# A change to a kernel

A Trainium2 kernel in Tile for eight cores. Each change is traced through the code before it is run; then its result is given, and at the end why.

## The inputs

From the reference program:

~~~python
D_MODEL = 1024
BATCH = 1
SEQ = 512
DEPTH = 2
DEC_BATCH = 1
DEC_SEQ = 512
PAST_LEN = 128
N_MIXERS = 2
N_A_LAYERS = (DEPTH + 1) // 2
N_B_LAYERS = DEPTH // 2
HEAD_DIM = 64
DILATION_PAIRS = ((128, 1), (512, 4), (2048, 16))
N_GROUPS_A = len(DILATION_PAIRS)
HEADS_PER_GROUP = 4
N_HEADS_A = N_GROUPS_A * HEADS_PER_GROUP
ATTN_WIDTH = N_HEADS_A * HEAD_DIM
CHUNK = 128
GATE_WIDTH = D_MODEL
N_SPATIAL_GROUPS = 8
SPATIAL_GROUP_WIDTH = GATE_WIDTH // N_SPATIAL_GROUPS
D_FF = 2816
CONV_WIDTH = 3
EPS = 1e-6
NEG_INF = -1e30
kernel_name = 'hybrid_dilated_attn_chunk_gmlp_encoder'
_drawn_inputs = setup_float32
def setup_float32(seed: int = 0) -> dict:
    key = jax.random.key(0)
    ks = jax.random.split(key, 18)
    f32 = jnp.float32
    def nrm(k, shape, scale):
        return jax.random.normal(k, shape, f32) * scale
    def gain(k, shape):
        return 1.0 + 0.02 * jax.random.normal(k, shape, f32)
    return {
        'x_prompt': nrm(ks[0], (BATCH, SEQ, D_MODEL), 1.0),
        'x_sample': nrm(ks[1], (DEC_BATCH, DEC_SEQ, D_MODEL), 1.0),
        'attn_norm_g': gain(ks[2], (N_A_LAYERS, D_MODEL)),
        'attn_w_qkv': nrm(ks[3], (N_A_LAYERS, D_MODEL, 3 * ATTN_WIDTH), D_MODEL ** -0.5),
        'attn_q_norm_g': gain(ks[4], (N_A_LAYERS, HEAD_DIM)),
        'attn_k_norm_g': gain(ks[5], (N_A_LAYERS, HEAD_DIM)),
        'attn_w_o': nrm(ks[6], (N_A_LAYERS, ATTN_WIDTH, D_MODEL), ATTN_WIDTH ** -0.5),
        'gmlp_norm_g': gain(ks[7], (N_B_LAYERS, D_MODEL)),
        'gmlp_w_in': nrm(ks[8], (N_B_LAYERS, D_MODEL, 2 * GATE_WIDTH), D_MODEL ** -0.5),
        'gmlp_v_norm_g': gain(ks[9], (N_B_LAYERS, GATE_WIDTH)),
        'gmlp_w_spatial': nrm(ks[10], (N_B_LAYERS, N_SPATIAL_GROUPS, CHUNK, CHUNK), CHUNK ** -0.5),
        'gmlp_b_spatial': gain(ks[11], (N_B_LAYERS, N_SPATIAL_GROUPS, CHUNK)),
        'gmlp_w_out': nrm(ks[12], (N_B_LAYERS, GATE_WIDTH, D_MODEL), GATE_WIDTH ** -0.5),
        'ffn_norm_g': gain(ks[13], (DEPTH, D_MODEL)),
        'ffn_w_up': nrm(ks[14], (DEPTH, D_MODEL, 2 * D_FF), D_MODEL ** -0.5),
        'ffn_conv_w': nrm(ks[15], (DEPTH, CONV_WIDTH, 2 * D_FF), CONV_WIDTH ** -0.5),
        'ffn_conv_b': nrm(ks[16], (DEPTH, 2 * D_FF), 0.02),
        'ffn_w_down': nrm(ks[17], (DEPTH, D_FF, D_MODEL), D_FF ** -0.5),
    }
def setup_float32(seed=0):
    import zlib
    import numpy as np
    out = dict(_drawn_inputs(seed))
    spreads = {}
    factors = {'attn_norm_g': 8.0,
     'attn_q_norm_g': 8.0,
     'attn_k_norm_g': 8.0,
     'gmlp_norm_g': 3.43,
     'gmlp_v_norm_g': 24.827,
     'gmlp_b_spatial': 24.855,
     'ffn_conv_b': 11.968,
     'ffn_norm_g': 8.0}
    for name, (base, spread) in spreads.items():
        noise = np.random.default_rng([zlib.crc32(name.encode()), seed]).standard_normal(out[name].shape)
        drawn = base * np.exp(spread * noise) if base else spread * noise
        out[name] = __import__('jax').numpy.asarray(drawn.astype(out[name].dtype))
    for name, factor in factors.items():
        out[name] = (out[name] * factor).astype(out[name].dtype)
    return out
def setup_inputs():
    return {k: jnp.asarray(v).astype(jnp.bfloat16) for k, v in setup_float32(0).items()}
~~~

## The kernel

This version passes the check below. Parts that the changes do not touch are left out, as marked.

~~~python
import ml_dtypes
import numpy as np
from concourse import bass, mybir
from concourse.kernels.custom_comms.operand import DstId, remote_transfer
from concourse.libnrt import (
    TRN2_NUM_CORES_PER_NODE as NODE,
    PhysicalAddress,
    get_dma_mask_from_physical,
    logical_to_physical_core_id,
)
BF = mybir.dt.bfloat16
F32 = mybir.dt.float32
F16 = mybir.dt.float16
OP = mybir.AluOpType
# ... lines 15 to 17 left out
EPS = 1e-6
# ... lines 19 to 21 left out
def _tables():
# ... lines 23 to 36 left out
    ident = np.eye(128, dtype=np.float32)
    cst = np.concatenate([ident, nd], axis=1).astype(ml_dtypes.bfloat16)
    return cst, sl
def kernel(tc, ins, outs):
    nc = tc.nc
    PE, ACT, DVE, POOL, SP = nc.tensor, nc.scalar, nc.vector, nc.gpsimd, nc.sync
# ... lines 43 to 46 left out
    hh = pid & 1
# ... lines 48 to 51 left out
    with ExitStack() as es:
# ... lines 53 to 56 left out
        def T(shape, dt=BF, name=None, bufs=None, pool=None, tag=None):
            kw = {}
            if bufs is not None:
                kw["bufs"] = bufs
            if tag is not None:
                kw["tag"] = tag
            return (pool or sb).tile(list(shape), dt, name=name, **kw)
        def P1(shape, dt=F32, name="p1"):
            return ps_[0].tile(list(shape), dt, name=name, tag="b1", bufs=p1n[0])
        def warm(n):
            pt = ps_[0].tile([128, 4, 128], F32, name="pwm", tag="wm", bufs=1)
            for _ in range(n):
                PE.matmul(pt[:], ones32[:], ones32[:].unsqueeze(1).to_broadcast([128, 4, 128]), start=True, stop=True)
        def P2(shape, dt=F32, name="p2"):
            return ps_[0].tile(list(shape), dt, name=name, tag="b2", bufs=2)
        oT = T([128, 2, 2, 3, 128], name="oT")
        rcv0 = [T([128, 8, 128], name=f"rcv0_{c}") for c in range(2)]
        rcvg = [T([128, 8, 128], name=f"rcvg_{c}") for c in range(2)]
# ... lines 75 to 78 left out
        finR = T([128, 2, 8, 512], name="finR")
        cst = T([128, 10 * 128], name="cst")
        ident = cst[:, 0:128]
# ... lines 82 to 85 left out
        mhalf = T([128, 24], F32, name="mhalf")
        wsT = T([128, 4, 128], name="wsT")
        gv = T([128, 512], name="gv")
        gcol = T([128, 4, 8], F32, name="gcol")
        qkcol = T([128, 2], F32, name="qkcol")
        bscol = T([128, 4], F32, name="bscol")
        ccol = [T([128, 4, 2, 11], F32, name=f"ccol{l}") for l in range(2)]
        x1T = T([128, 8, 256], name="x1T", tag="x13")
# ... lines 94 to 96 left out
        cc = es.enter_context(
# ... lines 98 to 104 left out
        free_sems = list(cc.sems)
# ... lines 106 to 110 left out
        def xfer(arm, phys, base, dst_rank, src, dst, sem, engines=None):
            pd = phys[base + dst_rank]
# ... lines 113 to 116 left out
            return remote_transfer(
                dst_ids=[DstId(rid=pa.rid, pnc=pa.pnc)],
                dma_engine_mask=m,
                remote_sem=sem.sem,
                src=src,
                dst=dst,
            )
        def send_pair(dst, src):
            sem = free_sems.pop(0)
            for arm, r, base, phys in arms():
                cc.remote_dma_fused([xfer(arm, phys, base, r ^ 1, src, dst, sem)])
            return sem
        order = tc.manual_schedule(engines={ENG.PE, ENG.Activation, ENG.DVE, ENG.Pool, ENG.SP})
        es.enter_context(order)
        ap_ = ExitStack()
        at = ap_.enter_context(tc.sbuf_pool(name="at", bufs=1))
        lp = [at]
        xn = T([128, 4, 1024], name="xn", pool=at)
        wqk = T([128, 8, 6, 64], name="wqk", pool=at)
        wvr = T([128, 8, 3, 64], name="wvr", pool=at)
        wgq = T([128, 8, 384], F16, name="wgq", pool=at)
        wgv = T([128, 8, 192], F16, name="wgv", pool=at)
        wo = T([128, 2, 3, 1024], name="wo", pool=at)
        xT = T([128, 8, 512], name="xT", pool=at)
        xown = T([128, 8, 256], name="xown", pool=at)
        grow = T([8, 4, 128], name="grow", pool=at)
        qkrow = T([2, 64], name="qkrow", pool=at)
        ACT.dma_start(out=cst[:, 0:128], in_=cst_d[:, 0:128])
        with tc.If(pid < 4) as cnd:
            for b in range(4):
                SP.dma_start(out=xn[:, b], in_=ins["x_prompt"][0].rearrange("(p b) d -> p b d", b=4)[:, b])
        with cnd.Else():
            for b in range(4):
                SP.dma_start(out=xn[:, b], in_=ins["x_sample"][0].rearrange("(p b) d -> p b d", b=4)[:, b])
        ACT.dma_start(out=grow[:, 0], in_=ins["attn_norm_g"][0].rearrange("(k p) -> k p", p=128))
        wq_v = ins["attn_w_qkv"][0].rearrange("(k p) (s i d) -> p k s i d", p=128, i=4, d=64)
        for k in range(8):
            SP.dma_start(out=wqk[:, k], in_=wq_v[:, k, 0:6, bass.ds(head, 1), :])
        for j, nm in enumerate(("attn_q_norm_g", "attn_k_norm_g")):
            ACT.dma_start(out=qkrow[j : j + 1, :], in_=ins[nm][0:1, :])
        for k in range(8):
            SP.dma_start(out=wvr[:, k], in_=wq_v[:, k, 6:9, bass.ds(head, 1), :])
        slope = T([128, 3], F32, name="slope", pool=at)
        SP.dma_start(out=slope[:], in_=sl_d[bass.ds(head, 1)][0])
# ... lines 161 to 166 stand in the diff
                SP.dma_start(out=wo[:, j, g], in_=wo_v[:, j, g])
        GROUPS = [(0, 2), (2, 2), (4, 2), (6, 2), (8, 2), (10, 1)]
        def load_up_group(l, gi, gate=None):
            v = ins["ffn_w_up"][l].rearrange("(k p) (s f) -> p k s f", p=128, s=2)
            m0, n = GROUPS[gi]
            pairt = []
            for s in range(2):
                w = T([128, 8, n * 128], name=f"wup{l}_{m0}_{s}", tag="wup", bufs=12)
                if gate is not None:
                    gate.memset(w[:, 0:8:4, 0:1], 0.0)
                for k0 in (0, 4):
                    SP.dma_start(out=w[:, k0 : k0 + 4], in_=v[:, k0 : k0 + 4, s, bass.ds(hh * 1408 + m0 * 128, n * 128)])
# ... lines 179 to 193 stand in the diff
        for l in range(2):
            POOL.memset(halo[l][:], 0.0)
        dummy = T([128, 1], name="dummy")
        DVE.memset(dummy[:], 0.0)
        ACT.activation(dummy[:], dummy[:], AF.Exp)
        warm(12)
        ssx = T([128, 4], F32, name="ssx", pool=at)
        qn = [T([128, 6, 64], F16, name=f"qn{b}", pool=at) for b in range(4)]
        vn_ = [T([128, 192], name=f"v{b}", pool=at) for b in range(4)]
        qkT = T([64, 2, 3, 4, 128], F16, name="qkT", pool=at)
        sums = [T([128, 6], F32, name=f"sums{b}", pool=at) for b in range(4)]
        pws = [T([128, 6], F32, name=f"pws{b}", pool=at) for b in range(4)]
        ee = T([128, 4], F32, name="ee", pool=at)
        vx = T([128, 4], F32, name="vx", pool=at)
        vpw = T([128, 4], F32, name="vpw", pool=at)
# ... lines 209 to 215 stand in the diff
                    DVE.tensor_copy(xTv[:, 0:4, b], pt[:])
                else:
                    ACT.copy(xTv[:, 4:8, b], pt[:])
        def x_square(b):
            jk = xown[:, 4 * (b // 2) : 4 * (b // 2) + 4].rearrange("p a t -> p (a t)")
            ACT.activation(jk, xn[:, b], AF.Square, accum_out=ssx[:, b : b + 1])
        def col_transpose(dst, row, n):
            pt = P1([128, 8], BF, name="pcol")
            cols = row.shape[1]
            PE.transpose(pt[:cols, :n], row, ident[:n, :n])
            DVE.tensor_copy(dst, pt[:cols, :n])
        pq = [None] * 4
        def qk_mm(bs):
            for b in bs:
                pq[b] = P1([128, 6, 64], name=f"pqk{b}") if b < 3 else ps_[0].tile([128, 6, 64], F32, name="pqk3", tag="wm", bufs=1)
            for k in range(8):
                for b in bs:
                    PE.matmul(pq[b][:].rearrange("p a d -> p (a d)"), xTv[:, k, b], wgq[:, k], start=(k == 0), stop=(k == 7))
        def qk_stat(b):
            sq = T([128, 6, 64], F32, name=f"sqq{b}", pool=at, tag="sqq", bufs=2)
# ... lines 236 to 248 stand in the diff
                pv4[0] = P2([128, 4, 256], name="pv4")
            for k in range(8):
                PE.matmul(pv4[0][:, b, 0:192], xTv[:, k, b], wgv[:, k], start=(k == 0), stop=(k == 7))
        def qk_t(b, t):
            pt = P1([64, 3, 128], F16, name=f"pqkT{b}{t}")
            for a in range(3):
                PE.transpose(pt[:, a], qn[b][:, 3 * t + a], ident16[:])
            if t == 0:
                DVE.tensor_scalar(qkT[:, 0, :, b], pt[:], qkcol[0:64, 0:1], None, op0=OP.mult)
            else:
# ... lines 259 to 308 stand in the diff
                POOL.tensor_copy(xown[:, 4 * q : 4 * q + 4, h * 128 : h * 128 + 128], xT[:, 4 * q : 4 * q + 4, bass.ds(bq_g * 256 + h * 128, 128)])
        stage = [T([64, 2, 3, 128], name=f"stage{c}", pool=at) for c in range(2)]
        Pr, Zs, Dz, PTs, Ss = [None] * 4, [None] * 4, [None] * 4, [None] * 4, [None] * 4
        def scores(b):
            S = P2([128, 768], name=f"S{b}")
            parts = [
                (S[:, 0:512], qkT[:, 0, 0, b], qkT[:, 1, 0].rearrange("p a c -> p (a c)"), nd[:, (3 - b) * 128 : (7 - b) * 128]),
                (S[:, 512:640], qkT[:, 0, 1, b], qkT[:, 1, 1, b], nd[:, 7 * 128 : 8 * 128]),
                (S[:, 640:768], qkT[:, 0, 2, b], qkT[:, 1, 2, b], nd[:, 8 * 128 : 9 * 128]),
            ]
            for g, (o, q, k, n) in enumerate(parts):
                PE.matmul(o, dhi[:, g], n, start=True, stop=False)
                PE.matmul(o, q, k, start=False, stop=True)
            Ss[b] = S
        def smax(b):
            S = Ss[b]
            nm = T([128, 1], F32, name=f"nm{b}", pool=at)
            Zs[b] = T([128, 1], F32, name=f"zs{b}", pool=at)
            DVE.tensor_reduce(nm[:], S[:], AX.X, OP.max, negate=True)
            Pr[b] = T([128, 768], name=f"pr{b}", pool=at, tag="pr", bufs=2)
            ACT.activation(Pr[b][:], S[:], AF.Exp, bias=nm[:], scale=1.0, accum_out=Zs[b][:])
        def inv_z(b):
            rz = T([128, 1], F32, name=f"rz{b}", pool=at)
            DVE.reciprocal(rz[:], Zs[b][:])
            Dz[b] = T([128, 128], F16, name=f"dz{b}", pool=at, tag="dz", bufs=2)
            DVE.tensor_scalar(Dz[b][:], ident16[:], rz[:], 32.0, op0=OP.mult, op1=OP.mult)
        def ptr(b):
            pt = [P1([128, 3, 128], name=f"pPT{b}_{e}") for e in range(2)]
            PTs[b] = T([128, 6, 128], name=f"PT{b}", pool=at, tag="PT", bufs=2)
            for j in range(6):
                PE.matmul(pt[j // 3][:, j % 3], Pr[b][:, j * 128 : (j + 1) * 128], Dz[b][:], start=True, stop=True)
            ACT.copy(PTs[b][:, 0:3], pt[0][:])
            DVE.tensor_copy(PTs[b][:, 3:6], pt[1][:])
        def pv(b):
            po = P1([64, 3, 128], name=f"po{b}")
# ... lines 344 to 348 left out
            ACT.copy(o, po[:].rearrange("d g (h u) -> d g h u", h=2))
        def send_o(c):
            sem = free_sems.pop(0)
            for arm, r, base, phys in arms():
                i = r & 3
                ts = []
                for j in range(4):
                    ts.append(
                        xfer(
                            arm, phys, base, (r & 4) + j,
                            stage[c][:, j >> 1],
                            oT[(i % 2) * 64 : (i % 2) * 64 + 64, i // 2, c],
                            sem,
# ... lines 362 to 364 left out
                cc.remote_dma_fused(ts)
            return sem
        pw_ = {}
        xo_v = xown[:].rearrange("p k (u c v) -> p k c u v", c=2, v=2)
        def w_o(c, dh, pool=None):
            pt = P1([128, 4, 128], name=f"pwo{c}{dh}")
            pw_[c, dh] = pt
            for e in range(4):
                d = 4 * dh + e
                for j in range(2):
                    for g in range(3):
                        PE.matmul(
                            pt[:, e], wo[:, j, g, d * 128 : (d + 1) * 128], oT[:, j, c, g],
                            start=(j == 0 and g == 0), stop=False,
                        )
                PE.matmul(pt[:, e].rearrange("p (u v) -> p u v", v=2), ident, xo_v[:, d, c], start=False, stop=True)
        def cat(t, c):
            return t.rearrange("p (u c v) -> p c u v", c=2, v=2)[:, c]
        def x1_out(c, dh, F):
            pt = pw_[c, dh]
# ... lines 385 to 406 stand in the diff
                POOL.tensor_copy(o, x1c.rearrange("p d (u v) -> p d u v", v=2))
        NR = 4
        class Ffn:
            def __init__(self, l, xg, hT, gT, X, wup):
                self.l, self.xg, self.hT, self.gT, self.X, self.wup = l, xg, hT, gT, X, wup
                self.raw, self.yr, self.sqt, self.pn = {}, {}, [None, None], None
            def w_of(self, m, s):
                gi = m // 2
                return self.wup[gi][s], m - GROUPS[gi][0]
            def raw_mm(self, m, cols, new):
                for s in range(2):
                    if new:
                        self.raw[m, s] = P1([128, 256], name=f"pr{self.l}_{m}_{s}")
                    w, mi = self.w_of(m, s)
                    for k in range(8):
                        PE.matmul(
                            cols(self.raw[m, s][:]), w[:, k, mi * 128 : (mi + 1) * 128], cols(self.xg[:, k, 1:257]),
                            start=(k == 0), stop=(k == 7),
                        )
            def raw_save(self, m):
                for s in range(2):
                    y = T([128, 258], name=f"yr{self.l}_{m}_{s}", pool=lp[0], tag=f"yr{m}{s}", bufs=1)
                    POOL.memset(y[:, 0:258:257], 0.0)
                    ACT.copy(y[:, 1:257], self.raw[m, s][:])
                    self.yr[m, s] = y
            def sq_half(self, c, dh):
                if dh == 0:
                    self.sqt[c] = xn[:, c].rearrange("p (k t) -> p k t", k=8)
                return self.sqt[c][:, 4 * dh : 4 * dh + 4]
            def sq(self, c):
                X = self.X[:, :, c * 128 : (c + 1) * 128]
                self.sqt[c] = T([128, 8, 128], name=f"sqf{self.l}{c}", pool=lp[0], tag=f"sq{c}", bufs=1)
                DVE.tensor_tensor(self.sqt[c][:], X, X, op=OP.mult)
# ... lines 440 to 453 left out
            def bcast(self, gate):
# ... lines 455 to 468 left out
                self.sem = free_sems.pop(0)
                for arm, r, base, phys in arms():
                    late = (r >> 1) & 1
                    cc.remote_dma_fused([xfer(arm, phys, base, r ^ 2, edge[:, 0 if late else 1], halo[l][:, 1 if late else 0], self.sem)])
# ... lines 473 to 477 left out
            def halo_in(self):
                cc.wait_inc(self.sem, 16, acquire=[halo[self.l][:]])
# ... lines 480 to 506 left out
            def full(self, m):
                pts = []
                for s in range(2):
                    pt = P1([128, 258], name=f"pu{self.l}_{m}_{s}")
# ... lines 511 to 590 left out
        def partial_out(psum, dh, xprev, rcv, snd, t, c):
            ds_ = slice(4 * dh, 4 * dh + 4)
            ACT.copy(snd[:, ds_], psum[:])
            DVE.tensor_tensor(t[:, ds_], psum[:], xprev[:, ds_, c * 128 : (c + 1) * 128], op=OP.add)
            return send_pair(rcv[:, ds_], snd[:, ds_])
        h0T = T([128, 8, 258], name="h0T", tag="hT")
        xg0 = T([128, 8, 258], name="xg0", tag="xg")
        gT0 = T([128, 11, 256], name="gT0", tag="gT")
        F0 = Ffn(0, xg0, h0T, gT0, x1T, wup0)
        def v_out():
            for b in range(4):
                ACT.activation(vn_[b][:], pv4[0][:, b, 0:192], AF.Copy, scale=vpw[:, b : b + 1])
# ... lines 603 to 622 stand in the diff
        pv(1)
        semA = send_o(0)
        inv_z(2)
        ptr(2)
        pv(2)
        inv_z(3)
        ptr(3)
        pv(3)
# ... lines 631 to 641 stand in the diff
                for s in range(2):
# ... lines 643 to 661 stand in the diff
        win = T([128, 8, 2, 512], name="win", pool=lp[0])
        wout = T([128, 4, 1024], name="wout", pool=lp[0])
        wsn = T([128, 4, 128], name="wsn", pool=lp[0])
        gvr = T([128, 512], name="gvr", pool=lp[0])
        wdn0 = T([128, 11, 1024], name="wdn0", tag="wdn", bufs=1)
        def gate0():
            for gi in range(3, 6):
                wup0.append(load_up_group(0, gi, DVE if gi == 3 else None))
            dv = ins["ffn_w_down"][0].rearrange("(m p) d -> p m d", p=128)
            for m in range(0, 11, 2):
                SP.dma_start(out=wdn0[:, m : min(11, m + 2)], in_=dv[:, m : min(11, m + 2)])
            win_v = ins["gmlp_w_in"][0].rearrange("(k p) (s f) -> p k s f", p=128, s=2)
            for s in (1, 0):
                for k0 in range(0, 8, 2):
                    SP.dma_start(out=win[:, k0 : k0 + 2, s], in_=win_v[:, k0 : k0 + 2, s, bass.ds(hh * 512, 512)])
            SP.dma_start(out=wsn[:], in_=ins["gmlp_w_spatial"][0].rearrange("g p q -> p g q")[:, bass.ds(hh * 4, 4), :])
            SP.dma_start(out=gvr[:], in_=ins["gmlp_v_norm_g"][0:1, bass.ds(hh * 512, 512)].to_broadcast([128, 512]))
        F0.run(cb, gate0)
# ... lines 680 to 710 stand in the diff
        vg = [T([128, 512], name=f"vg{c}", pool=lp[0]) for c in range(2)]
        ssv = [T([128, 1], F32, name=f"ssv{c}", pool=lp[0]) for c in range(2)]
        sqg = [None, None]
        scg = [None, None]
        def resid_in(c, t, rcv, sems_, Xn, xg, gidx):
            for q in range(2):
                ks = slice(4 * q, 4 * q + 4)
                cc.wait_inc(sems_[q], 16, acquire=[rcv[:, ks]])
                DVE.tensor_tensor(Xn[:, ks, c * 128 : (c + 1) * 128], t[:, ks], rcv[:, ks], op=OP.add)
                for k in range(4 * q, 4 * q + 4):
                    src = Xn[:, k, c * 128 : (c + 1) * 128]
                    if k % 2 == 0:
                        ACT.activation(xg[:, k], src, AF.Copy, scale=gcol[:, gidx, k : k + 1])
                    else:
                        DVE.tensor_scalar(xg[:, k], src, gcol[:, gidx, k : k + 1], None, op0=OP.mult)
        def g_in(c):
            resid_in(c, tt[c], rcv0[c], sem0[c], x2T, xgm[c], 1)
# ... lines 728 to 733 stand in the diff
            for k in range(8):
                PE.matmul(pv_[:], xgm[c][:, k], win[:, k, 1], start=(k == 0), stop=(k == 7))
                if k == 4:
                    pss = P1([128, 1], name=f"pssg{c}")
                    for kk in range(8):
                        PE.matmul(pss[:], sqg[c][:, kk], ones1[:], start=(kk == 0), stop=(kk == 7))
            sse = T([128, 1], F32, name=f"sseg{c}", pool=lp[0])
            DVE.tensor_scalar(sse[:], pss[:], 1024 * EPS, 1.0 / 1024, op0=OP.add, op1=OP.mult)
            scg[c] = T([128, 1], F32, name=f"sc{c}", pool=lp[0])
            POOL.tensor_tensor(scg[c][:], sse[:], mhalf[:, 0:1], op=OP.pow)
            ACT.activation(vt[c][:], pv_[:], AF.Gelu_apprx_tanh, scale=scg[c][:])
        def g_u(c):
            pu_ = P1([128, 512], name=f"pgu{c}")
            for k in range(8):
                PE.matmul(pu_[:], xgm[c][:, k], win[:, k, 0], start=(k == 0), stop=(k == 7))
            ACT.activation(ut[c][:], pu_[:], AF.Gelu_apprx_tanh, scale=scg[c][:])
        def v_stat(c):
            DVE.tensor_tensor_reduce(vg[c][:], vt[c][:], vt[c][:], 1.0, 0.0, OP.mult, OP.add, ssv[c][:])
            sem = send_pair(rcvv[c][:], ssv[c][:])
            DVE.tensor_tensor(vg[c][:], vt[c][:], gv[:], op=OP.mult)
            return sem
        def v_norm(c, sem):
            cc.wait_inc(sem, 16, acquire=[rcvv[c][:]])
            st = T([128, 1], F32, name=f"st{c}", pool=lp[0])
            DVE.tensor_scalar(st[:], ssv[c][:], rcvv[c][:], 1024 * EPS, op0=OP.add, op1=OP.add)
            rv = T([128, 1], F32, name=f"rv{c}", pool=lp[0])
            POOL.tensor_tensor(rv[:], st[:], mhalf[:, 0:1], op=OP.pow)
            vq = vt[c]
            DVE.tensor_scalar(vq[:], vg[c][:], rv[:], None, op0=OP.mult)
            return vq
        def g_spatial(c, vq):
            pS = P1([128, 4, 128], name=f"pS{c}")
            y = T([128, 4, 128], name=f"y{c}", pool=lp[0], tag="y", bufs=2)
            for g in range(4):
                PE.matmul(pS[:, g], wsT[:, g], vq[:, g * 128 : (g + 1) * 128], start=True, stop=True)
            for g in range(4):
# ... lines 770 to 785 stand in the diff
                        PE.matmul(po[:, d - 4 * dh], wout[:, g, d * 128 : (d + 1) * 128], yT[:, g], start=(g == 0), stop=(g == 3))
                semg[c][dh] = partial_out(po, dh, x2T, rcvg[c], snd[c], tg[c], c)
# ... lines 788 to 822 stand in the diff
        F1.sq(1)
        F1.pss(0)
        wdn1 = T([128, 11, 1024], name="wdn1", tag="wdn", bufs=1)
        def gate1():
            wup1.append(load_up_group(1, 5, DVE))
            dv = ins["ffn_w_down"][1].rearrange("(m p) d -> p m d", p=128)
            for half, off in ((1, (1 - hh) * 512), (0, hh * 512)):
                for m0 in range(0, 11, 3):
                    m1 = min(11, m0 + 3)
                    SP.dma_start(out=wdn1[:, m0:m1, half * 512 : half * 512 + 512], in_=dv[:, m0:m1, bass.ds(off, 512)])
        F1.run(lambda t: t[:, 128:256], gate1)
        x3own = T([128, 4, 256], name="x3own", pool=lp[0])
# ... lines 835 to 841 stand in the diff
                PE.matmul(po[:], gT1[:, m, cs], wdn1[:, m, 512:1024], start=(m == 0), stop=(m == 10))
# ... lines 843 to 852 stand in the diff
                PE.matmul(pd[:], gT1[:, m, cs], wdn1[:, m, f0:f1], start=(m == 0), stop=(m == 10))
# ... lines 854 to 874 stand in the diff
~~~

## The check

Each version is built for the chip and then run in the instruction-level simulator with its race detector on. The run must end, and the outputs must be finite and agree with the reference within bounds. A version can fail by a data race, a semaphore race, a deadlock, NaN or inf, wrong values, a read of memory that it has not written, or a refusal by the build. The simulator fills memory that was never written with NaN and refuses most reads of bytes that still belong to an earlier tile. Tile gives a tile its slot at its first write; tiles of one tag take their slots in the order in which the code first writes them, while other ready work may be reordered; a deadlock over slots is found when the kernel is built.

## Change 1, to the kernel above

~~~diff
--- before.py
+++ after.py
@@ -161,6 +161,15 @@
         SP.dma_start(out=cst[:, 128:], in_=cst_d[:, 128:])
         SP.dma_start(out=grow[:, 1], in_=ins["gmlp_norm_g"][0].rearrange("(k p) -> k p", p=128))
         SP.dma_start(out=grow[:, 2:4], in_=ins["ffn_norm_g"].rearrange("l (k p) -> k l p", p=128))
+        bsrow = T([4, 128], name="bsrow", pool=at)
+        SP.dma_start(out=bsrow[:], in_=ins["gmlp_b_spatial"][0][bass.ds(hh * 4, 4), :])
+        crow = [T([11, 4, 2, 128], name=f"crow{l}", pool=at) for l in range(2)]
+        for l in range(2):
+            for t in range(3):
+                cv = ins["ffn_conv_w"][l, t].rearrange("(s e m c) -> m s e c", s=2, e=2, m=11)
+                SP.dma_start(out=crow[l][:, t], in_=cv[:, :, bass.ds(hh, 1), :])
+            cv = ins["ffn_conv_b"][l].rearrange("(s e m c) -> m s e c", s=2, e=2, m=11)
+            SP.dma_start(out=crow[l][:, 3], in_=cv[:, :, bass.ds(hh, 1), :])
         wo_v = ins["attn_w_o"][0].rearrange("(g j r) d -> r j g d", g=3, j=2)
         for j in range(2):
             for g in range(3):
@@ -179,15 +188,6 @@
                 pairt.append(w)
             return pairt
         wup0 = [load_up_group(0, 0), load_up_group(0, 1)]
-        bsrow = T([4, 128], name="bsrow", pool=at)
-        SP.dma_start(out=bsrow[:], in_=ins["gmlp_b_spatial"][0][bass.ds(hh * 4, 4), :])
-        crow = [T([11, 4, 2, 128], name=f"crow{l}", pool=at) for l in range(2)]
-        for l in range(2):
-            for t in range(3):
-                cv = ins["ffn_conv_w"][l, t].rearrange("(s e m c) -> m s e c", s=2, e=2, m=11)
-                SP.dma_start(out=crow[l][:, t], in_=cv[:, :, bass.ds(hh, 1), :])
-            cv = ins["ffn_conv_b"][l].rearrange("(s e m c) -> m s e c", s=2, e=2, m=11)
-            SP.dma_start(out=crow[l][:, 3], in_=cv[:, :, bass.ds(hh, 1), :])
         DVE.memset(ones32[:], 32.0)
         DVE.memset(ones1[:], 1.0)
         DVE.memset(mhalf[:], -0.5)
@@ -209,7 +209,7 @@
         xTv = xT[:].rearrange("p k (u b) -> p k b u", b=4)
         def x_transpose(b):
             for hf in range(2):
-                pt = P1([128, 4, 128], BF, name=f"pxT{b}{hf}")
+                pt = (P1, P2)[hf]([128, 4, 128], BF, name=f"pxT{b}{hf}")
                 for k in range(4):
                     PE.transpose(pt[:, k], xn[:, b, (4 * hf + k) * 128 : (4 * hf + k + 1) * 128], ident)
                 if hf == 0:
@@ -236,13 +236,12 @@
             ACT.activation(sq[:], pq[b][:], AF.Square)
             s6 = T([128, 6], F32, name=f"s6{b}", pool=at, tag="s6", bufs=2)
             DVE.tensor_reduce(s6[:], sq[:], AX.X, OP.add)
+            DVE.tensor_scalar(ee[:, b : b + 1], ssx[:, b : b + 1], 64 * EPS / 1024, 64 * EPS * EPS, op0=OP.mult, op1=OP.add)
             DVE.tensor_scalar(sums[b][:], s6[:], ee[:, b : b + 1], None, op0=OP.add)
-        def qk_pow(b, t):
-            c = slice(3 * t, 3 * t + 3)
-            POOL.tensor_tensor(pws[b][:, c], sums[b][:, c], mhalf[:, 0:3], op=OP.pow)
-        def qk_norm(b, t):
-            c = slice(3 * t, 3 * t + 3)
-            DVE.tensor_tensor(qn[b][:, c], pq[b][:, c], pws[b][:, c].unsqueeze(2).to_broadcast([128, 3, 64]), op=OP.mult)
+        def qk_pow(b):
+            POOL.tensor_tensor(pws[b][:], sums[b][:], mhalf[:, 0:6], op=OP.pow)
+        def qk_norm(b):
+            DVE.tensor_tensor(qn[b][:], pq[b][:], pws[b][:].unsqueeze(2).to_broadcast([128, 6, 64]), op=OP.mult)
         pv4 = [None]
         def v_mm(b):
             if b == 0:
@@ -259,50 +258,47 @@
                 ACT.copy(qkT[:, 1, :, b], pt[:])
         for b in range(4):
             x_transpose(b)
-            x_square(b)
             if b == 0:
                 DVE.tensor_copy(ident16[:], ident)
                 col_transpose(gcol[:, 0], grow[:, 0], 8)
         col_transpose(qkcol[0:64, :], qkrow[:], 2)
+        x_square(0)
+        x_square(1)
+        for k in range(8):
+            DVE.tensor_scalar(wgq[:, k], wqk[:, k].rearrange("p a d -> p (a d)"), gcol[:, 0, k : k + 1], None, op0=OP.mult)
         DVE.tensor_scalar(qkcol[0:64, 0:1], qkcol[0:64, 0:1], qkcol[0:64, 1:2], 8.0, op0=OP.mult, op1=OP.mult)
         for k in range(8):
-            DVE.tensor_scalar(wgq[:, k], wqk[:, k].rearrange("p a d -> p (a d)"), gcol[:, 0, k : k + 1], None, op0=OP.mult)
+            DVE.tensor_scalar(wgv[:, k], wvr[:, k].rearrange("p a d -> p (a d)"), gcol[:, 0, k : k + 1], None, op0=OP.mult)
+        dhi = T([128, 3, 128], F16, name="dhi", pool=at)
         qk_mm((0, 1))
-        DVE.tensor_scalar(ee[:], ssx[:], 64 * EPS / 1024, 64 * EPS * EPS, op0=OP.mult, op1=OP.add)
-        DVE.tensor_scalar(vx[:], ssx[:], 1024 * EPS, None, op0=OP.add)
         qk_stat(0)
-        qk_pow(0, 1)
-        qk_pow(0, 0)
+        qk_pow(0)
         qk_stat(1)
-        qk_pow(1, 1)
+        qk_pow(1)
+        x_square(2)
         qk_mm((2,))
-        dhi = T([128, 3, 128], F16, name="dhi", pool=at)
-        for k in range(8):
-            DVE.tensor_scalar(wgv[:, k], wvr[:, k].rearrange("p a d -> p (a d)"), gcol[:, 0, k : k + 1], None, op0=OP.mult)
+        x_square(3)
         qk_stat(2)
-        qk_pow(2, 1)
-        qk_norm(0, 1)
+        qk_pow(2)
+        qk_norm(0)
         qk_mm((3,))
         v_mm(0)
-        qk_norm(0, 0)
-        qk_norm(1, 1)
+        qk_norm(1)
         qk_stat(3)
-        qk_pow(3, 1)
+        qk_pow(3)
+        DVE.tensor_scalar(vx[:], ssx[:], 1024 * EPS, None, op0=OP.add)
         POOL.tensor_tensor(vpw[:], vx[:], mhalf[:, 0:4], op=OP.pow)
-        qk_pow(1, 0)
-        qk_pow(2, 0)
-        qk_pow(3, 0)
         for g in range(3):
             DVE.tensor_scalar(dhi[:, g], ident, slope[:, g : g + 1], None, op0=OP.mult)
         qk_t(0, 1)
         v_mm(1)
-        qk_norm(2, 1)
         qk_t(0, 0)
+        qk_norm(2)
         qk_t(1, 1)
         v_mm(2)
-        qk_norm(3, 1)
+        qk_t(2, 1)
+        qk_norm(3)
         v_mm(3)
-        qk_t(2, 1)
         qk_t(3, 1)
         for h in range(2):
             for q in range(2):
@@ -385,22 +381,24 @@
             xg = F.xg
             if dh == 1:
                 x1c = xn[:, 2 + c, 0:512].rearrange("p (k t) -> p k t", k=4)
+            sq = F.sq_half(c, dh)
+            ds_ = slice(4 * dh, 4 * dh + 4)
+            o = x1T[:, ds_].rearrange("p d (u c v) -> p c d u v", c=2, v=2)[:, c]
+            if dh == 0:
+                src = pt
+                ACT.activation(sq, pt[:], AF.Square)
+            else:
+                src = x1c
+                DVE.tensor_copy(x1c, pt[:])
+                DVE.tensor_tensor(sq, x1c, x1c, op=OP.mult)
             for e in range(4):
                 d = 4 * dh + e
-                src = pt[:, e].rearrange("p (u v) -> p u v", v=2)
+                i = src[:, e].rearrange("p (u v) -> p u v", v=2)
                 dst = cat(xg[:, d, 1:257], c)
                 if dh == 0:
-                    ACT.activation(dst, src, AF.Copy, scale=gcol[:, 2, d : d + 1])
+                    ACT.activation(dst, i, AF.Copy, scale=gcol[:, 2, d : d + 1])
                 else:
-                    DVE.tensor_scalar(dst, src, gcol[:, 2, d : d + 1], None, op0=OP.mult)
-            sq = F.sq_half(c, dh)
-            if dh == 0:
-                ACT.activation(sq, pt[:], AF.Square)
-            else:
-                DVE.tensor_copy(x1c, pt[:])
-                DVE.tensor_tensor(sq, x1c, x1c, op=OP.mult)
-            ds_ = slice(4 * dh, 4 * dh + 4)
-            o = x1T[:, ds_].rearrange("p d (u c v) -> p c d u v", c=2, v=2)[:, c]
+                    DVE.tensor_scalar(dst, i, gcol[:, 2, d : d + 1], None, op0=OP.mult)
             if dh == 0:
                 ACT.copy(o, pt[:].rearrange("p d (u v) -> p d u v", v=2))
             else:
@@ -603,20 +601,17 @@
         scores(0)
         v_out()
         smax(0)
-        qk_norm(1, 0)
         qk_t(1, 0)
         scores(1)
         smax(1)
-        qk_norm(2, 0)
         qk_t(2, 0)
         inv_z(0)
         ptr(0)
         inv_z(1)
         scores(2)
-        qk_norm(3, 0)
-        qk_t(3, 0)
         smax(2)
         ptr(1)
+        qk_t(3, 0)
         pv(0)
         scores(3)
         smax(3)
@@ -631,11 +626,6 @@
         semB = send_o(1)
         for j in range(1, 4):
             col_transpose(gcol[:, j], grow[:, j], 8)
-        cc.wait_inc(semA, 16, acquire=[oT[:, :, 0]])
-        w_o(0, 0)
-        x1_out(0, 0, F0)
-        w_o(0, 1)
-        x1_out(0, 1, F0)
         for l in range(2):
             pt = P1([128, 8, 16], BF, name=f"pcc{l}")
             for t in range(4):
@@ -643,19 +633,24 @@
                     PE.transpose(pt[:, t * 2 + s, 0:11], crow[l][:, t, s], ident[:11, :11])
             DVE.tensor_copy(ccol[l][:].rearrange("p t s m -> p (t s) m"), pt[:, :, 0:11])
         col_transpose(bscol[:], bsrow[:], 4)
+        cc.wait_inc(semA, 16, acquire=[oT[:, :, 0]])
+        w_o(0, 0)
+        x1_out(0, 0, F0)
+        w_o(0, 1)
+        x1_out(0, 1, F0)
         psx.close()
         ps_[0] = es.enter_context(tc.psum_pool(name="ps8", bufs=1, reuse_waits="tile"))
         p1n[0] = 7
         ca = lambda t: cat(t, 0)
         cb = lambda t: cat(t, 1)
-        for m in range(2):
-            F0.raw_mm(m, ca, True)
         F0.pss(0)
         cc.wait_inc(semB, 16, acquire=[oT[:, :, 1]])
+        F0.raw_mm(0, ca, True)
         w_o(1, 0)
         x1_out(1, 0, F0)
         w_o(1, 1)
         x1_out(1, 1, F0)
+        F0.raw_mm(1, ca, True)
         wup0.append(load_up_group(0, 2, DVE))
         ap_.close()
         lp[0] = es.enter_context(tc.sbuf_pool(name="late", bufs=1, reuse_waits="tile"))
@@ -680,31 +675,6 @@
         ACT.activation(dummy[:], dummy[:], AF.Gelu_apprx_tanh)
         tt = [T([128, 8, 128], name=f"tt{c}", pool=lp[0]) for c in range(2)]
         snd = [T([128, 8, 128], name=f"snd{c}", pool=lp[0]) for c in range(2)]
-        sem0 = [[None, None], [None, None]]
-        for c in range(2):
-            for dh in range(2):
-                if c == 0 and dh == 0:
-                    pds = [P1([128, 128], name=f"pdq{d}") for d in range(4)]
-                    for m0, m1 in ((0, 8), (8, 11)):
-                        for d in range(4):
-                            for m in range(m0, m1):
-                                PE.matmul(pds[d][:], wdn0[:, m, d * 128 : (d + 1) * 128], gT0[:, m, 0:128], start=(m == 0), stop=(m == 10))
-                    for d in range(4):
-                        ACT.copy(snd[0][:, d], pds[d][:])
-                        DVE.tensor_tensor(tt[0][:, d], pds[d][:], x1T[:, d, 0:128], op=OP.add)
-                    sem0[0][0] = send_pair(rcv0[0][:, 0:4], snd[0][:, 0:4])
-                    continue
-                pd = P1([128, 4, 128], name=f"pd{c}{dh}")
-                for d in range(4 * dh, 4 * dh + 4):
-                    for m in range(11):
-                        PE.matmul(pd[:, d - 4 * dh], wdn0[:, m, d * 128 : (d + 1) * 128], gT0[:, m, c * 128 : (c + 1) * 128], start=(m == 0), stop=(m == 10))
-                sem0[c][dh] = partial_out(pd, dh, x1T, rcv0[c], snd[c], tt[c], c)
-            if c == 0:
-                pt = P1([128, 4, 128], BF, name="pws")
-                for g in range(4):
-                    PE.transpose(pt[:, g], wsn[:, g], ident)
-                DVE.tensor_copy(wsT[:], pt[:])
-                DVE.tensor_scalar(gv[:], gvr[:], 32.0, None, op0=OP.mult)
         xgm = [T([128, 8, 128], name=f"xgm{c}", pool=lp[0]) for c in range(2)]
         ut = [T([128, 512], name=f"ut{c}", pool=lp[0]) for c in range(2)]
         vt = [T([128, 512], name=f"vt{c}", pool=lp[0]) for c in range(2)]
@@ -728,6 +698,33 @@
             sqg[c] = T([128, 8, 128], name=f"sqg{c}", pool=lp[0], tag=f"sq{c}", bufs=1)
             X = x2T[:, :, c * 128 : (c + 1) * 128]
             DVE.tensor_tensor(sqg[c][:], X, X, op=OP.mult)
+        sem0 = [[None, None], [None, None]]
+        for c in range(2):
+            for dh in range(2):
+                if c == 0 and dh == 0:
+                    pds = [P1([128, 128], name=f"pdq{d}") for d in range(4)]
+                    for m0, m1 in ((0, 8), (8, 11)):
+                        for d in range(4):
+                            for m in range(m0, m1):
+                                PE.matmul(pds[d][:], wdn0[:, m, d * 128 : (d + 1) * 128], gT0[:, m, 0:128], start=(m == 0), stop=(m == 10))
+                    for d in range(4):
+                        ACT.copy(snd[0][:, d], pds[d][:])
+                        DVE.tensor_tensor(tt[0][:, d], pds[d][:], x1T[:, d, 0:128], op=OP.add)
+                    sem0[0][0] = send_pair(rcv0[0][:, 0:4], snd[0][:, 0:4])
+                    continue
+                pd = P1([128, 4, 128], name=f"pd{c}{dh}")
+                for d in range(4 * dh, 4 * dh + 4):
+                    for m in range(11):
+                        PE.matmul(pd[:, d - 4 * dh], wdn0[:, m, d * 128 : (d + 1) * 128], gT0[:, m, c * 128 : (c + 1) * 128], start=(m == 0), stop=(m == 10))
+                if c == 1 and dh == 1:
+                    g_in(0)
+                sem0[c][dh] = partial_out(pd, dh, x1T, rcv0[c], snd[c], tt[c], c)
+            if c == 0:
+                pt = P1([128, 4, 128], BF, name="pws")
+                for g in range(4):
+                    PE.transpose(pt[:, g], wsn[:, g], ident)
+                DVE.tensor_copy(wsT[:], pt[:])
+                DVE.tensor_scalar(gv[:], gvr[:], 32.0, None, op0=OP.mult)
         def g_v(c):
             pv_ = P1([128, 512], name=f"pgv{c}")
             pss = None
@@ -770,16 +767,21 @@
                 DVE.scalar_tensor_tensor(y[:, g], pS[:, g], bscol[:, g : g + 1], ut[c][:, g * 128 : (g + 1) * 128], op0=OP.add, op1=OP.mult)
             return y
         def g_yt(c, y):
-            pt = P1([128, 4, 128], BF, name=f"pyT{c}")
-            for g in range(4):
-                PE.transpose(pt[:, g], y[:, g], ident)
             yT = T([128, 4, 128], name=f"yT{c}", pool=lp[0], tag="yT", bufs=2)
-            ACT.copy(yT[:], pt[:])
+            for hf in range(2):
+                pt = P1([128, 2, 128], BF, name=f"pyT{c}{hf}")
+                for g in range(2):
+                    PE.transpose(pt[:, g], y[:, 2 * hf + g], ident)
+                o = yT[:, 2 * hf : 2 * hf + 2]
+                if hf == 0:
+                    ACT.copy(o, pt[:])
+                else:
+                    DVE.tensor_copy(o, pt[:])
             return yT
         semg = [[None, None], [None, None]]
         tg = [T([128, 8, 128], name=f"tg{c}", pool=lp[0]) for c in range(2)]
-        def g_out(c, yT):
-            for dh in range(2):
+        def g_out(c, yT, dhs=(0, 1)):
+            for dh in dhs:
                 po = P1([128, 4, 128], name=f"pgo{c}{dh}")
                 for d in range(4 * dh, 4 * dh + 4):
                     for g in range(4):
@@ -788,35 +790,36 @@
         wout_v = ins["gmlp_w_out"][0].rearrange("(k p) d -> p k d", p=128)
         for e in range(2):
             SP.dma_start(out=wout[:, 2 * e : 2 * e + 2], in_=wout_v[:, bass.ds(hh * 4 + 2 * e, 2), :])
-        g_in(0)
         g_v(0)
-        g_u(0)
         g_in(1)
         sv0 = v_stat(0)
         wup1 = [load_up_group(1, 0, DVE)]
+        g_u(0)
         g_v(1)
         vq0 = v_norm(0, sv0)
         sv1 = v_stat(1)
         wup1.append(load_up_group(1, 1, DVE))
+        g_u(1)
         y0 = g_spatial(0, vq0)
-        g_u(1)
         yT0 = g_yt(0, y0)
-        g_out(0, yT0)
-        wup1.append(load_up_group(1, 2, DVE))
         vq1 = v_norm(1, sv1)
+        g_out(0, yT0, (0,))
         y1 = g_spatial(1, vq1)
+        g_out(0, yT0, (1,))
         yT1 = g_yt(1, y1)
         ACT.activation(dummy[:], dummy[:], AF.Silu)
+        wup1.append(load_up_group(1, 2, DVE))
         x3T = T([128, 8, 256], name="x3T", tag="x13")
         h1T = T([128, 8, 258], name="h1T", tag="hT")
         xg1 = T([128, 8, 258], name="xg1", tag="xg")
         gT1 = T([128, 11, 256], name="gT1", tag="gT")
         F1 = Ffn(1, xg1, h1T, gT1, x3T, wup1)
-        g_out(1, yT1)
+        g_out(1, yT1, (0,))
+        resid_in(0, tg[0], rcvg[0], semg[0], x3T, xg1[:, :, 1:129], 3)
+        g_out(1, yT1, (1,))
+        F1.sq(0)
         wup1.append(load_up_group(1, 3, DVE))
         wup1.append(load_up_group(1, 4))
-        resid_in(0, tg[0], rcvg[0], semg[0], x3T, xg1[:, :, 1:129], 3)
-        F1.sq(0)
         for m in range(2):
             F1.raw_mm(m, lambda t: t[:, 0:128], True)
         resid_in(1, tg[1], rcvg[1], semg[1], x3T, xg1[:, :, 129:257], 3)
@@ -835,7 +838,8 @@
         POOL.tensor_copy(x3own[:], x3T[:, bass.ds((pid_g & 1) * 4, 4), :])
         fin = [tg[c][:, 0:4].rearrange("p d t -> p (d t)") for c in range(2)]
         semf = [None, None]
-        for c in range(2):
+        semo = []
+        def other_half(c):
             cs = slice(c * 128, (c + 1) * 128)
             po = P1([128, 512], name=f"pfo{c}")
             for m in range(11):
@@ -843,10 +847,7 @@
             sf = snd[c][:, 0:4].rearrange("p d t -> p (d t)")
             ACT.copy(sf, po[:])
             semf[c] = send_pair(rcvf[c][:], sf)
-        parts = [(0, 0, 512), (1, 0, 256), (1, 256, 512)]
-        semo = []
-        waited = [False, False]
-        for c, f0, f1 in parts:
+        def own_half(c, f0, f1):
             cs = slice(c * 128, (c + 1) * 128)
             pd = P1([128, f1 - f0], name=f"pfw{c}{f0}")
             for m in range(11):
@@ -854,21 +855,30 @@
                 if m == 0:
                     for j in range(f0 // 128, f1 // 128):
                         PE.matmul(pd[:, j * 128 - f0 : (j + 1) * 128 - f0], x3own[:, j, cs], ident, start=False, stop=False)
-            if not waited[c]:
+            if f0 == 0:
                 cc.wait_inc(semf[c], 16, acquire=[rcvf[c][:]])
-                waited[c] = True
             DVE.tensor_tensor(fin[c][:, f0:f1], pd[:], rcvf[c][:, f0:f1], op=OP.add)
             sem = free_sems.pop(0)
-            semo.append(sem)
             for arm, r, base, phys in arms():
                 cc.remote_dma_fused([xfer(arm, phys, base, 0, fin[c][:, f0:f1], finR[:, c, r, f0:f1], sem)])
-        for (c, f0, f1), sem in zip(parts, semo):
+            return sem
+        def store(c, f0, f1, sem):
             for arm, r, base, phys in arms((ENG.Pool, ENG.SP)):
                 if r == 0:
                     cc.wait_inc(sem, 4 * 16 + 4 * 8, acquire=[finR[:, c, :, f0:f1]])
                     for a in range(2):
-                        for bh in range(2):
-                            SP.dma_start(
-                                out=outs[a][0, bh * 256 + c * 128 : bh * 256 + c * 128 + 128, :].rearrange("p (e f) -> p e f", e=2)[:, :, f0:f1],
-                                in_=finR[:, c, a * 4 + bh * 2 : a * 4 + bh * 2 + 2, f0:f1],
-                            )
+                        o = outs[a][0].rearrange("(b c p) (e f) -> c p b e f", b=2, c=2, e=2)[c][:, :, :, f0:f1]
+                        i = finR[:, c, a * 4 : a * 4 + 4, f0:f1].rearrange("p (b e) f -> p b e f", b=2)
+                        if f1 - f0 == 512:
+                            SP.dma_start(out=o, in_=i)
+                        else:
+                            for e in range(2):
+                                SP.dma_start(out=o[:, :, e], in_=i[:, :, e])
+        other_half(0)
+        s0 = own_half(0, 0, 512)
+        other_half(1)
+        store(0, 0, 512, s0)
+        s1 = own_half(1, 0, 256)
+        s2 = own_half(1, 256, 512)
+        store(1, 0, 256, s1)
+        store(1, 256, 512, s2)
~~~

### Trace

1. Hunks, in order.
 - The `bsrow` and `crow` loads move ahead of `wo` on SP.
 - `x_transpose` alternates tags b1 and b2.
 - `ee` is computed per column in `qk_stat`; `qk_pow` and `qk_norm` cover 6 columns.
 - The Q/K/V front is reordered: `x_square`, `wgv`, `qk_norm`, `qk_t`.
 - `x1_out` squares or copies first, and its dh=1 scaling reads `x1c`.
 - `qk_t(3, 0)` moves after `ptr(1)`.
 - The `crow`/`bscol` transposes precede `wait_inc(semA)`.
 - `F0.pss(0)` precedes `raw_mm`, and `raw_mm(1)` follows `x1_out(1, 1)`.
 - The down-projection loop follows `g_in`'s definition and calls `g_in(0)` inside.
 - `g_yt` uses two PSUM tiles; `g_out` takes `dhs`.
 - gMLP and FFN1 calls are reordered.
 - The tail is split into `other_half`, `own_half` and `store`, with merged output DMAs.

2. Moved loads. `bsrow` and `crow` are tiles of `at`, written by SP and read by `PE.transpose(pt[:, t * 2 + s, 0:11], crow[l][:, t, s], ...)` before `ap_.close()`. Only queue position changes, and the transposes depend on those writes.

3. Is a bf16 tile legal under b2? `P2([128, 4, 128], BF)` needs 1024 B per partition; `S` at 768 fp32 needs 3072 B, two banks, and `pv4` at 4×256 fp32 needs 4096 B, also two. The four new tiles reuse two slots. `ACT.copy(xTv[:, 4:8, b], pt[:])` frees each before the second next one. Output dtype equals input dtype, as a TensorE transpose requires. `pv4` then takes a freed slot, `S0` the other; `scores(1)` needs `pv4`'s slot, and `v_out()` stands ahead of it.

4. Statistics. Could `ee[:, b]` be read before `ssx[:, b]` exists? `x_square(0)` and `(1)` precede `qk_stat(0)`; `x_square(2)` precedes `qk_stat(2)`; `x_square(3)` precedes `qk_stat(3)`. `vx` reads all of `ssx` after `qk_stat(3)`, so four columns are written. The junk output `xown` is overwritten by the later Pool copies, whose tile dependency is tracked. `mhalf[:, 0:6]` lies inside 24 columns, and the broadcast shape [128,3,64] became [128,6,64], matching `qn` and `pq`.

5. Slots of b1 in the front. The initial `p1n` is left out. Live count: `pq0`, `pq1`, `pq2` are three at most, `pq3` being on `wm`. The next b1 tile is in `qk_t(0, 1)`, after `qk_norm(0)` and `qk_norm(1)`, so two are already releasable in code order. `qk_norm(2)` stands before `qk_t(1, 1)`. The old order held `pq` tiles longer, past `v_out`, so demand falls.

6. Operands of `scores`. `scores(0)` reads K of all four b: `qk_t(0,1)`, `(1,1)`, `(2,1)`, `(3,1)` all precede it, each after its full `qk_norm`. Q for b=1 is made before `scores(1)`, for b=2 before `scores(2)`, and for b=3, `qk_t(3, 0)` after `ptr(1)` still stands before `scores(3)`. `dhi` is filled before the first. The removed `qk_norm(b, 0)` calls lose nothing, because the six-column write already made those halves.

7. `x1_out`. For dh=0, `src = pt`, [128,4,128]; `src[:, e]` gives [128,128] and splits into (u v). For dh=1, `DVE.tensor_copy(x1c, pt[:])` precedes `tensor_scalar(dst, i, ...)`; the copy is bf16, one added rounding in the normalised input. `x1c` is `xn[:, 2 + c, 0:512]` and `sq` is `xn[:, c]`: rows 2,3 against 0,1, so no overlap. `Pool.tensor_copy(o, x1c...)` still reads after the copy.

8. PSUM after `ps8`. `pss`'s body is left out. Allowing it one b1 tile, the code order makes 1 + 2 (`raw_mm(0)`) + `pwo` + 2 (`raw_mm(1)`); each `pwo` is drained by its `x1_out`. Even counting both `pwo` tiles the total is 7 = `p1n[0]`. `raw_mm(0, ca)` reads columns written by `x1_out(0, *)`; `F0.pss(0)` needs both halves of `sqt[0]`, already written.

9. `g_in(0)` before the last `partial_out`. Does it wait on something not sent? It needs `sem0[0][0]` and `sem0[0][1]`; at c=1, dh=1 both have been assigned and both partners run the same order, with those sends earlier. `sem0` is a closure name bound before the call, and `xgm`, `sqg`, `x2T` exist. `pd11` stays live across the wait, one slot of seven. Would `x2T` share a slot with `x1T`, still read by that `partial_out`? Its line is left out; the printed tag "x13" pairs `x1T` with `x3T`, and nothing printed puts `x2T` there.

10. gMLP order. `scg[0]` from `g_v(0)` precedes `g_u(0)`; `ut[0]` precedes `g_spatial(0, vq0)`. `g_u(1)` follows `g_v(1)` and precedes `g_spatial(1, vq1)`. `wsT` and `gv` are made in the c==0 branch. `y` and `yT` have two buffers, one for each c. `g_yt` fills `yT[:, 0:2]` and `[:, 2:4]`, all four g. `semg[0]` has both entries before `resid_in(0, tg[0], ...)`, and that call stands after the creation of `x3T` and `xg1`. The slot of `x3T` needs `x1T`'s last read, the down projection, long issued.

11. Weight tag. Twelve `wup` slots hold wup0's six pairs; each wup1 pair comes after `F0.run`. Delaying group 2 past `yT1` is safe, since `raw_mm` for m=0,1 uses group 0.

12. Tail waits. Every core sends `semf[0]`, then `s0`, then `semf[1]`, and only then does rank 0 wait in `store(0, 0, 512, s0)` for `4 * 16 + 4 * 8` = 96, the value of the old code. Each `s0` depends on a partner's `semf[0]`, sent before any `store`. Rank 0 itself has already sent `semf[1]`, so its partner is not held. No cycle of cores appears. Each piece has its own semaphore, as before.

13. Output access patterns. `"(b c p) (e f) -> c p b e f"` gives row b·256+c·128+p and column e·512+f; the source index is a·4+b·2+e, equal to the old `a * 4 + bh * 2 + e`. At 512 wide, e and f merge on both sides (step 512, count 512), leaving p, b, and 1024; at 256 wide, `o[:, :, e]` and `i[:, :, e]` are [128,2,256]. Partitions stay in dim 0 on the SBUF side, the form that the Trainium skill's DMA page requires. Each DRAM element is named once.

14. `own_half` order. `fin[0]` is `tg[0][:, 0:4]`, last read by `resid_in(0)` long before. `rcvf[c]` is waited on at f0 == 0; for (1, 256, 512) the wait was made in (1, 0, 256).

15. No fault is established. The riskiest access is `g_in(0)` ahead of the last `partial_out`; the lines assigning `sem0[0][0]` and `sem0[0][1]` earlier close it. Residual doubt lies in the left-out bodies of `pss` and `run` and in the four-dimensional output DMA. The forecast is a pass.

Verdict before the run: it passes the check (chance of passing: 77 in 100).

### Result

The version passed the check.

## Why change 1 passed

A near version deadlocked:

~~~text
concourse.bass_interp.DeadlockException: Deadlock detected!
Tile pcol_413 (needed by I-414, InstMatmult from kernel.py::225) is waiting for a slot of tag 'b1' of pool 'ps' (bufs=3); all of that tag's slots are held by pqk0_326, pqk1_327, pqk2_360.
If the tiles on a line above must be live at the same time, raise bufs= for their tag or give some of them another tag.
Core 0, ins I-415, InstTensorCopy from kernel.py::226 deadlocked waiting for instruction I-414, InstMatmult from kernel.py::225 to complete in instruction I-415
Core 0, ins I-416, InstTensorScalarPtr from kernel.py::298 deadlocked waiting for instruction I-415, InstTensorCopy from kernel.py::226 to complete in instruction I-416
[cut]
~~~

From that version to this one (the hunks that bear on the fault; 2 others are left out):

~~~diff
--- before.py
+++ after.py
@@ -239,10 +239,8 @@
             DVE.tensor_scalar(ee[:, b : b + 1], ssx[:, b : b + 1], 64 * EPS / 1024, 64 * EPS * EPS, op0=OP.mult, op1=OP.add)
             DVE.tensor_scalar(sums[b][:], s6[:], ee[:, b : b + 1], None, op0=OP.add)
-        def qk_pow(b, t):
-            c = slice(3 * t, 3 * t + 3)
-            POOL.tensor_tensor(pws[b][:, c], sums[b][:, c], mhalf[:, 0:3], op=OP.pow)
-        def qk_norm(b, t):
-            c = slice(3 * t, 3 * t + 3)
-            DVE.tensor_tensor(qn[b][:, c], pq[b][:, c], pws[b][:, c].unsqueeze(2).to_broadcast([128, 3, 64]), op=OP.mult)
+        def qk_pow(b):
+            POOL.tensor_tensor(pws[b][:], sums[b][:], mhalf[:, 0:6], op=OP.pow)
+        def qk_norm(b):
+            DVE.tensor_tensor(qn[b][:], pq[b][:], pws[b][:].unsqueeze(2).to_broadcast([128, 6, 64]), op=OP.mult)
         pv4 = [None]
         def v_mm(b):
@@ -264,46 +262,41 @@
                 DVE.tensor_copy(ident16[:], ident)
                 col_transpose(gcol[:, 0], grow[:, 0], 8)
+        col_transpose(qkcol[0:64, :], qkrow[:], 2)
         x_square(0)
         x_square(1)
         for k in range(8):
             DVE.tensor_scalar(wgq[:, k], wqk[:, k].rearrange("p a d -> p (a d)"), gcol[:, 0, k : k + 1], None, op0=OP.mult)
+        DVE.tensor_scalar(qkcol[0:64, 0:1], qkcol[0:64, 0:1], qkcol[0:64, 1:2], 8.0, op0=OP.mult, op1=OP.mult)
         for k in range(8):
             DVE.tensor_scalar(wgv[:, k], wvr[:, k].rearrange("p a d -> p (a d)"), gcol[:, 0, k : k + 1], None, op0=OP.mult)
+        dhi = T([128, 3, 128], F16, name="dhi", pool=at)
         qk_mm((0, 1))
         qk_stat(0)
-        qk_pow(0, 1)
+        qk_pow(0)
         qk_stat(1)
-        qk_pow(1, 1)
-        qk_pow(0, 0)
+        qk_pow(1)
         x_square(2)
         qk_mm((2,))
         x_square(3)
         qk_stat(2)
-        qk_pow(2, 1)
-        qk_norm(0, 1)
-        qk_norm(1, 1)
+        qk_pow(2)
+        qk_norm(0)
         qk_mm((3,))
         v_mm(0)
+        qk_norm(1)
         qk_stat(3)
-        qk_pow(3, 1)
+        qk_pow(3)
         DVE.tensor_scalar(vx[:], ssx[:], 1024 * EPS, None, op0=OP.add)
         POOL.tensor_tensor(vpw[:], vx[:], mhalf[:, 0:4], op=OP.pow)
-        qk_pow(1, 0)
-        qk_pow(2, 0)
-        qk_pow(3, 0)
-        dhi = T([128, 3, 128], F16, name="dhi", pool=at)
         for g in range(3):
             DVE.tensor_scalar(dhi[:, g], ident, slope[:, g : g + 1], None, op0=OP.mult)
-        col_transpose(qkcol[0:64, :], qkrow[:], 2)
-        DVE.tensor_scalar(qkcol[0:64, 0:1], qkcol[0:64, 0:1], qkcol[0:64, 1:2], 8.0, op0=OP.mult, op1=OP.mult)
-        qk_norm(0, 0)
         qk_t(0, 1)
         v_mm(1)
-        qk_norm(2, 1)
+        qk_t(0, 0)
+        qk_norm(2)
         qk_t(1, 1)
-        qk_t(0, 0)
         v_mm(2)
-        qk_norm(3, 1)
         qk_t(2, 1)
+        qk_norm(3)
         v_mm(3)
         qk_t(3, 1)
@@ -609,9 +602,7 @@
         v_out()
         smax(0)
-        qk_norm(1, 0)
         qk_t(1, 0)
         scores(1)
         smax(1)
-        qk_norm(2, 0)
         qk_t(2, 0)
         inv_z(0)
~~~

The near version failed on tag `b1`, which has three slots in the front part (`bufs=3` in the message). `qk_mm((0, 1))` and `qk_mm((2,))` fill them with `pqk0`, `pqk1` and `pqk2`; `pqk3` is on `wm`.

In the near version `col_transpose(qkcol[0:64, :], qkrow[:], 2)` came after all three, while each tile still had columns to be read: by `qk_norm(0, 0)`, by `qk_norm(1, 0)`, and for `pqk2` by both `qk_norm(2, 1)` and `qk_norm(2, 0)`. The first stood on DVE behind the copy out of `pcol` (I-415) and the `qkcol` scale (I-416), the others later. `pcol` (I-414) waited for a slot that only those reads could free. The message names this tile and its three holders; that `qk_norm(0, 0)` closes the cycle is read from the code, since the message is cut.

Here two edits prevent it. The `col_transpose` stands before `qk_mm((0, 1))`. `qk_norm(0)` and `qk_norm(1)` read all six columns before `qk_t(0, 1)` and `qk_t(0, 0)` need slots, and `qk_norm(2)` precedes `qk_t(1, 1)`. Either edit alone would likely suffice (not run). The deciding rule comes from the message and Tile's slot rule: a slot is reused only after its tile's last reader, and, in an ordered schedule with all of the tag's slots held, the reader that is to free one must not stand behind an instruction that depends on the tile waiting for the slot.

On a chip. No chip run of this version is shown, and a pass in the simulator leaves that open.

The trace in hindsight. Step 5 decided it: three `pq` tiles on `b1`, the next one "in `qk_t(0, 1)`, after `qk_norm(0)` and `qk_norm(1)`". The recount agrees, and the message supplies the slot count that step 5 lacked: three, so the fit is exact. Step 5 does not say that the `qkcol` transpose also takes a `b1` slot, which is free because it comes before `qk_mm((0, 1))`. Step 15 ranked `g_in(0)` as riskiest; the near failure lay in step 5's slots instead. Step 8 assumed one tile for the left-out `pss`, and step 9 left the tag of `x2T` open. The result settles both doubts for the simulator, and the output DMA of step 13 as well.

To carry over. When a transpose or a split of a read is moved in an ordered Tile schedule, count the live tiles of its PSUM tag at that point. If they hold all of its slots, check that at least one slot's last reader does not stand, on its own engine, behind an instruction that waits for the new tile.
